# A change to a kernel

A Trainium2 kernel in raw Bass. Each change is traced through the code before it is run; then its result is given, and at the end why.

## The inputs

From the reference program:

~~~python
D_MODEL = 1024
BATCH = 1
SEQ = 1024
DEPTH = 1
HEAD_DIM = 64
BLOCK = 128
NEG_INF = -1e30
A_HEADS = 8
A_KV_HEADS = 2
A_WINDOW = 128
B_HEADS = 8
B_PATTERNS = ((128, 1), (512, 4), (2048, 16))
C_HEADS = 8
IDX_HEADS = 4
IDX_DIM = 64
TOPK_MAX = 256
D_HEADS = 8
N_BRANCH = 4
BRANCH_WIDTH = 8 * HEAD_DIM
N_ALIBI_HEADS = A_HEADS + B_HEADS + C_HEADS
D_FF = 2816
CONV_WIDTH = 3
LN_EPS = 1e-5
DEEPNORM_ALPHA = (2 * DEPTH) ** 0.25
DEEPNORM_BETA = (8 * DEPTH) ** -0.25
IN_SPLIT_SIZES = (
    A_HEADS * HEAD_DIM, A_KV_HEADS * HEAD_DIM, A_KV_HEADS * HEAD_DIM,
    B_HEADS * HEAD_DIM, B_HEADS * HEAD_DIM, B_HEADS * HEAD_DIM,
    C_HEADS * HEAD_DIM, HEAD_DIM, HEAD_DIM, IDX_HEADS * IDX_DIM, IDX_DIM, IDX_HEADS,
    D_HEADS * HEAD_DIM, D_HEADS * HEAD_DIM, D_HEADS * HEAD_DIM, D_HEADS,
)
IN_WIDTH = sum(IN_SPLIT_SIZES)
kernel_name = "hybrid_gated_parallel_mixer_deepnorm"
_drawn_inputs = setup_inputs
def setup_inputs(seed: int = 0) -> dict:
    key = jax.random.key(seed)
    ks = jax.random.split(key, 17)
    nrm = lambda k, shape, scale: jax.random.normal(k, shape, jnp.float32) * scale
    return {
        "x": nrm(ks[0], (BATCH, SEQ, D_MODEL), 1.0),
        "w_in": nrm(ks[1], (DEPTH, D_MODEL, IN_WIDTH), D_MODEL ** -0.5),
        "b_forget": jnp.linspace(1.0, 6.0, D_HEADS, dtype=jnp.float32)[None] + nrm(ks[2], (DEPTH, D_HEADS), 0.1),
        "sinks": nrm(ks[3], (DEPTH, A_HEADS), 0.5),
        "w_branch": nrm(ks[4], (DEPTH, N_BRANCH, BRANCH_WIDTH, D_MODEL), BRANCH_WIDTH ** -0.5),
        "w_gate": nrm(ks[5], (DEPTH, D_MODEL, N_BRANCH * D_MODEL), D_MODEL ** -0.5),
        "b_gate": nrm(ks[6], (DEPTH, N_BRANCH * D_MODEL), 0.1),
        "w_out": nrm(ks[7], (DEPTH, D_MODEL, D_MODEL), DEEPNORM_BETA * D_MODEL ** -0.5),
        "ln1_g": 1.0 + nrm(ks[8], (DEPTH, D_MODEL), 0.02),
        "ln1_b": nrm(ks[9], (DEPTH, D_MODEL), 0.02),
        "w_up": nrm(ks[10], (DEPTH, D_MODEL, D_FF), D_MODEL ** -0.5),
        "w_ffn_gate": nrm(ks[11], (DEPTH, D_MODEL, D_FF), D_MODEL ** -0.5),
        "conv_w": nrm(ks[12], (DEPTH, CONV_WIDTH, D_FF), CONV_WIDTH ** -0.5),
        "conv_b": nrm(ks[13], (DEPTH, D_FF), 0.02),
        "w_down": nrm(ks[14], (DEPTH, D_FF, D_MODEL), DEEPNORM_BETA * D_FF ** -0.5),
        "ln2_g": 1.0 + nrm(ks[15], (DEPTH, D_MODEL), 0.02),
        "ln2_b": nrm(ks[16], (DEPTH, D_MODEL), 0.02),
    }
def setup_inputs(seed=0):
    import zlib
    import numpy as np
    out = dict(_drawn_inputs(seed))
    spreads = {}
    factors = {'sinks': 6.62,
     'b_gate': 7.101,
     'ln1_g': 2.854,
     'ln1_b': 2.708,
     'conv_b': 8.0,
     'ln2_g': 2.863,
     'ln2_b': 2.858}
    for name, (base, spread) in spreads.items():
        noise = np.random.default_rng([zlib.crc32(name.encode()), seed]).standard_normal(out[name].shape)
        drawn = base * np.exp(spread * noise) if base else spread * noise
        out[name] = jnp.asarray(drawn.astype(out[name].dtype))
    for name, factor in factors.items():
        out[name] = (out[name] * factor).astype(out[name].dtype)
    return out
~~~

## The kernel

This version passes the check below. Parts that the changes do not touch are left out, as marked.

~~~python
import math
from contextlib import ExitStack
import numpy as np
import concourse.bass as bass
from concourse import mybir
F32 = mybir.dt.float32
F32R = mybir.dt.float32r
BF16 = mybir.dt.bfloat16
U32 = mybir.dt.uint32
U8 = mybir.dt.uint8
ALU = mybir.AluOpType
ACT = mybir.ActivationFunctionType
P = 128
D_MODEL = 1024
SEQ = 1024
NTOK = SEQ // P
NKT = D_MODEL // P
HALF = 512
HD = 64
HEADS = 8
BRANCH_WIDTH = HEADS * HD
IDX_HEADS = 4
TOPK = 256
D_FF = 2816
NFF = D_FF // P
NCONV = 3
H_SLOTS = 8
# ... lines 28 to 30 left out
A, B, C, D = range(4)
# ... lines 32 to 38 left out
SLOPES = {A: SLOPE[0::3], B: SLOPE[1::3], C: SLOPE[2::3]}
SCALE = HD ** -0.5
IW_ROW = HD + HEADS
DIST0 = SEQ - P
FIRST_TOPK = TOPK // P
# ... lines 44 to 49 left out
PT_SLOTS = 3
# ... lines 51 to 61 left out
    def next(self, k=1):
        self.n += k
        return self.n
# ... lines 65 to 87 left out
BANK_OF = [sorted(set(_banks), key=_banks.index).index(g) for g in _banks]
# ... lines 89 to 91 left out
    return br in (B, D) or (br, pr) == (A, 0)
# ... lines 93 to 109 left out
    elif br in (B, D):
# ... lines 111 to 127 left out
    if br in (B, D):
        return g == 1 or (pr < PAIRS - 1 and g in (7, 18))
    return g == 3 and (br, pr) != (C, 0)
def topk_at(br, g):
    return {B: (4, 5, 7, 8, 9, 12, 16, 18, 20), A: (1, 3, 8)}.get(br, ()).count(g)
def steps():
    out = [("x",), ("ik_f_iw",), ("iq", 0), ("iq", 1), ("iw",), ("scores",)]
    for nb, br in enumerate(BRANCH_ORDER):
        if br == C:
# ... lines 137 to 144 stand in the diff
        out += [("v_c",)] if br == C else [("v", br, 0)]
        out += [("attn", br, pr) for pr in range(PAIRS)]
        out += [("osplit", br), ("merge", br, nb == 0)]
    out += [("outproj",), ("up",), ("down",)]
# ... lines 149 to 155 left out
def build_layer(nc, x, w_in, b_forget, sinks, w_branch, w_gate, b_gate, w_out, ln1_g, ln1_b,
# ... lines 157 to 159 left out
    def sem(name):
        return ctx.enter_context(nc.semaphore(name))
    def sb(name, shape, dt=F32, scope=ctx):
        return scope.enter_context(nc.sbuf_tensor(name, shape, dt))
    with ctx:
        act_hi = sb("act_hi", [P, NKT, SEQ], F32R)
        act_lo = sb("act_lo", [P, NKT, SEQ], F32R)
# ... lines 167 to 171 left out
        gate_bias = sb("gate_bias", [P, 4 * NKT])
        convw = sb("convw", [P, NCONV, NFF])
        convb = sb("convb", [P, NFF])
# ... lines 175 to 177 left out
        heads = sb("heads", [P, 8, SEQ], F32R, mixer)
        o_t = sb("o_t", [P, 4, SEQ], F32, mixer)
        score = sb("score", [P, SC_COLS], F32, mixer)
        prob = sb("prob", [P, 3, SEQ], F32, mixer)
        pt_hi = sb("pt_hi", [P, PT_SLOTS, HALF], F32R, mixer)
        pt_lo = sb("pt_lo", [P, PT_SLOTS, HALF], F32R, mixer)
# ... lines 184 to 186 left out
        o_top = sb("o_top", [P, HALF], F32, mixer)
        ident_b = sb("ident_b", [P, P], BF16, mixer)
        causal_b = sb("causal_b", [P, P], BF16, mixer)
        causal_neg = sb("causal_neg", [P, P], F32, mixer)
        iw_t = sb("iw_t", [P, NTOK, IDX_HEADS], F32, mixer)
        forget = sb("forget", [P, 1], F32, mixer)
# ... lines 193 to 198 stand in the diff
        gelu_s = sb("gelu_s", [P, SEQ], F32, ffn)
        ffn.close()
        projection = ExitStack()
        wo_late = sb("wo_late", [P, 2, 4, D_MODEL], F32R, projection)
        wo_early = sb("wo_early", [P, 2, 4, D_MODEL], F32R, projection)
# ... lines 204 to 206 left out
        pair = [ctx.enter_context(nc.psum_tensor(f"pair{k}", [P, 1024], F32)) for k in range(2)]
        chunk2 = ctx.enter_context(nc.psum_tensor("chunk2", [P, 1024], F32))
        obank2 = ctx.enter_context(nc.psum_tensor("obank2", [P, 1024], F32))
        chunk = [chunk2[:, 0:HALF], chunk2[:, HALF:1024]]
        obank = [obank2[:, 0:HALF], obank2[:, HALF:1024]]
        c_dram = nc.dram_tensor("c_forget", [HEADS, SEQ], F32, kind="Internal").ap()
        x_loaded = [sem(f"x_loaded{t}") for t in range(NTOK)]
        params_loaded = sem("params_loaded")
        late_params = sem("late_params")
        ident_ready = sem("ident_ready")
        consts_ready = sem("consts_ready")
        raw_loaded = [sem(f"raw_loaded{k}") for k in range(2)]
        hi_ready = sem("hi_ready")
        lo_ready = sem("lo_ready")
        down_used = sem("down_used")
        pair_full = [sem(f"pair_full{k}") for k in range(2)]
        pair_free = [sem(f"pair_free{k}") for k in range(2)]
        q_placed = sem("q_placed")
# ... lines 225 to 230 stand in the diff
        obank_free = sem("obank_free")
        act_part = sem("act_part")
        vec_step = sem("vec_step")
        act_step = sem("act_step")
        pool_step = sem("pool_step")
        exp_done = sem("exp_done")
        rsum_ready = sem("rsum_ready")
        prob_ready = sem("prob_ready")
        pv_used = sem("pv_used")
        vec_part = sem("vec_part")
        c_ready = sem("c_ready")
        c_stored = sem("c_stored")
        c_bias = [sem(f"c_bias{k}") for k in range(2)]
        bias_used = sem("bias_used")
        split_done = sem("split_done")
        ln_loaded = sem("ln_loaded")
        out_ready = sem("out_ready")
        scaled = sem("scaled")
        out_shifted = sem("out_shifted")
        out_stored = sem("out_stored")
        block = ctx.enter_context(nc.Block())
        junk = {where: free.bitcast(U8).rearrange("p (s x) -> p s x", s=2) for where, free in
                (("merge", o_top[:, :]), (B, mid[:, 6, 0:HALF]), (A, prob[:, 0, HALF:SEQ]))}
        v_view = heads[:, 6:8, :].rearrange("p s x -> p (s x)").rearrange(
            "p (t h c) -> p t h c", h=2, c=P)
# ... lines 256 to 261 stand in the diff
        ring_list = []
        split_order = []
        tile_released = []
        def ln_stat(t):
# ... lines 266 to 284 left out
        def half_cols(h):
            return slice(h * HALF, (h + 1) * HALF)
# ... lines 287 to 295 left out
        def w_tile(src, c0, cols, kt=NKT):
# ... lines 297 to 340 left out
        for step in STEPS:
# ... lines 342 to 350 left out
        def split_into(part, g):
            kt, cols, k_out = ring_list[g]
            return (w_hi, w_lo)[part][:, split_index[g] % 2, 0:kt * cols] if k_out is None else wo_tile(part, k_out)
        @block.tensor
        def _(pe):
            ring, chunks, obanks, pvs = Tally(), Tally(), Tally(), Tally()
            tiles, halves, splits, probs = (Tally(), Tally()), Tally(), Tally(), Tally()
# ... lines 358 to 364 stand in the diff
                u = chunks.next() - 1
                if u >= 2:
                    pe.wait_ge(chunk_free, u - 1)
                return chunk[u % 2]
            def weights(kt, cols):
                g = ring.next() - 1
                pe.wait_ge(hi_ready, g + 1)
                pe.wait_ge(lo_ready, g + 1)
                n = split_index[g]
                return ring_view(w_hi, n, kt, cols), ring_view(w_lo, n, kt, cols)
# ... lines 375 to 377 left out
            def project_parts(tile, x_hi, x_lo, kt=NKT, cols=P, arriving=False):
                hi, lo = weights(kt, cols)
                dst = next_pair(tile)
                use = tiles[tile].n
                for s in range(0, SEQ, HALF):
                    for k in range(kt):
                        if arriving and s == 0:
                            pe.wait_ge(split_done, splits.next())
                        for n, (w, a) in enumerate(((hi, x_hi), (hi, x_lo), (lo, x_hi))):
                            last = nc.tensor.matmul(dst[0:cols, s:s + HALF], w[:, k, :], a[:, k, s:s + HALF],
                                                    start=(k == 0 and n == 0), stop=(k == kt - 1 and n == 2))
                        if k % 2 == 1 and (s == 0 or k < kt - 1):
                            yield
                last.then_inc(pair_full[tile], 1)
                tile_released.append((pair_full[tile], use))
            def project_halves():
                hi, lo = weights(NKT, P)
                for s in (0, HALF):
# ... lines 396 to 398 left out
                    for k in range(NKT):
                        for n, (w, a) in enumerate(((hi, act_hi), (hi, act_lo), (lo, act_hi))):
                            last = nc.tensor.matmul(pair[1][:, s:s + HALF], w[:, k, :], a[:, k, s:s + HALF],
                                                    start=(k == 0 and n == 0), stop=(k == NKT - 1 and n == 2))
                        if k == NKT - 1:
                            last.then_inc(half_full, 1)
# ... lines 405 to 410 stand in the diff
                        between(1)
                    t = next_chunk()
                    for j in range(4):
                        last = nc.tensor.transpose(t[:, j * P:(j + 1) * P],
                                                   src[:, (4 * c + j) * P:(4 * c + j + 1) * P], ident[:])
                    last.then_inc(chunk_full, 1)
            def stacked_scores(tile, q, k_hi, k_lo, n, mask_at=None, at=0, beside=0):
                dst = next_pair(tile, beside)[:, at:SEQ]
                for s, m in pieces(n):
                    masked = mask_at is not None and s <= mask_at < s + m
                    nc.tensor.matmul(dst[:, s:s + m], q, k_hi[:, s:s + m], start=True, stop=False)
                    last = nc.tensor.matmul(dst[:, s:s + m], q, k_lo[:, s:s + m], start=False, stop=not masked)
                    if masked:
                        last = nc.tensor.matmul(dst[:, mask_at:mask_at + P], ident_b[:], causal_b[:],
                                                start=False, stop=True)
                last.then_inc(pair_full[tile], 1)
            def scores(br, pr, u):
                h, e, i, k0, n = units_of(br, pr)[u]
                kv = {A: h // 4, C: 0}.get(br, e)
                stacked_scores(0, heads[:, e, i * P:(i + 1) * P],
                               heads[:, 2 + 2 * kv, k0 * P:k0 * P + n], heads[:, 3 + 2 * kv, k0 * P:k0 * P + n],
                               n, i * P if br == D else None, score_at(br, u), scores_beside(br, pr, u))
            def attention(br, pr, filler):
# ... lines 434 to 436 left out
                def transposes(j, c):
# ... lines 438 to 441 left out
                    for kb, halves in group_chunks(br, j)[c]:
                        for w in halves:
                            s = (kb - units[2 * j + w][3]) * P
                            last = nc.tensor.transpose(t[:, at:at + P], prob_slot(br, 2 * j + w)[:, s:s + P], ident[:])
                            at += P
                    last.then_inc(chunk_full, 1)
                def values(j, c):
# ... lines 449 to 455 left out
                    slot = (pvs.next() - 1) % PT_SLOTS
                    pe.wait_ge(chunk_free, chunk_base[j] + c + 1)
                    at = 0
                    for b, (kb, halves) in enumerate(chunks_of[c]):
# ... lines 460 to 463 left out
                        for w, part in enumerate((pt_hi, pt_lo)):
                            last = nc.tensor.matmul(obank[BANK_OF[j] % 2][:, q0:q0 + width], v,
# ... lines 466 to 469 left out
                    if c < len(chunks_of) - 1 or not BANK_EDGE[j][1]:
                        last.then_inc(pv_used, 1)
                    else:
                        last.then_inc(obank_full, 1)
                def fill(parts):
                    for _ in range(parts):
                        next(filler, None)
                chunk_base = chunk_bases(br, pr, chunks.n)
                if (br, pr) == (C, 0):
                    fill(2)
                    scores(br, pr, 0)
                    scores(br, pr, 1)
                if pr == 0:
                    scores(br, pr, 2)
# ... lines 484 to 493 stand in the diff
                    fill(2)
                for g in range(len(stream) + 2):
                    j, c = stream[g] if g < len(stream) else (NGROUPS, 1)
                    for p, u in asked(br, pr, g):
# ... lines 498 to 505 left out
                    if g == 2:
                        pe.wait_ge(chunk_free, chunk_base[1])
# ... lines 508 to 524 left out
            for at, step in enumerate(STEPS):
                kind = step[0]
                if kind == "x":
                    first = []
                    for t in range(NTOK):
                        pe.wait_ge(x_loaded[t], 16)
                        for c in range(2):
                            dst = next_chunk()
                            for j in range(4):
                                k = 4 * c + j
                                last = nc.tensor.transpose(dst[:, j * P:(j + 1) * P],
                                                           mid[:, t, k * P:(k + 1) * P], ident[:])
                            last.then_inc(chunk_full, 1)
                        if t == NTOK // 2 - 1:
                            pe.wait_ge(chunk_free, chunks.n)
# ... lines 540 to 543 left out
                    pe.wait_ge(chunk_free, chunks.n)
                    for tile in first:
                        for _part in tile:
                            pass
                    early.update((at + 1, at + 2))
# ... lines 549 to 556 stand in the diff
                        next(tile)
                    scores(step[1], step[2], 0)
                    next(tile)
                    next(tile)
                    scores(step[1], step[2], 1)
                    for _part in tile:
                        pass
                elif kind == "kv_c":
                    project(1, act_hi, act_lo)
                elif kind == "iw":
                    pe.wait_ge(pair_free[0], tiles[0].n - 1)
                    transpose_tokens(staged)
                elif kind == "v_c":
# ... lines 570 to 583 stand in the diff
                    for dt in range(1, NKT):
                        project(gate_tile(dt), act_hi, act_lo)
                        if step[1] == D and dt >= 4:
                            skip_wo_tile()
                        project(branch_tile(dt - 1), o_hi, o_lo, kt=O_TILES, arriving=dt == 1)
                    project(branch_tile(NKT - 1), o_hi, o_lo, kt=O_TILES)
                elif kind == "outproj":
                    for _k in range(4, NKT):
                        skip_wo_tile()
                    def transpose_x1(t):
                        pe.wait_ge(split_done, merged + NKT + t + 1)
                        for c in range(2):
                            dst = next_chunk()
                            for j in range(4):
                                k = 4 * c + j
                                last = nc.tensor.transpose(dst[:, j * P:(j + 1) * P],
                                                           mid[:, t, k * P:(k + 1) * P], ident[:])
                            last.then_inc(chunk_full, 1)
                    merged = splits.n
                    for t in range(NTOK):
                        dst = next_pair((t + 1) % 2)
                        for k in range(NKT):
# ... lines 606 to 609 left out
                            for m, (a, w) in enumerate(((act_hi, 0), (act_hi, 1), (act_lo, 0))):
                                for s in (0, HALF):
                                    last = nc.tensor.matmul(dst[:, s:s + HALF], a[:, k, t * P:(t + 1) * P],
# ... lines 613 to 632 left out
                elif kind == "down":
                    banks = [pair[1], pair[0], chunk2, obank2]
                    for half in range(2):
# ... lines 636 to 640 left out
                        for t, k in order:
# ... lines 642 to 654 left out
                            hi, lo = rows[k]
                            slot = (half * NFF + k) % H_SLOTS
                            for s in (0, HALF):
                                for m, (l, r) in enumerate(((h_hi, hi), (h_hi, lo), (h_lo, hi))):
                                    last = nc.tensor.matmul(banks[t][:, s:s + HALF],
# ... lines 660 to 672 left out
        def _(sp):
            ring = Tally()
            def load_weights(source):
                dram, kt, cols, _k = source
                g = ring.next() - 1
                if g >= 2:
                    sp.wait_ge(lo_ready, g - 1)
# ... lines 680 to 685 left out
            for t in range(NTOK):
# ... lines 687 to 689 left out
                sp.dma_start(mid[:, t, :], x[0, t * P:(t + 1) * P, :]).then_inc(x_loaded[t], 16)
            def forget_bias(h):
                if h == 0:
                    sp.wait_ge(c_stored, 16)
                sp.wait_ge(bias_used, h + 1)
                sp.dma_start((bias, dist)[h % 2][:, :], c_dram[h].partition_broadcast(P)
                             ).then_inc(c_bias[h % 2], 16)
            for step in STEPS[3:]:
                late = step[0] == "attn" and step[1] == D and 0 < step[2] < PAIRS - 1
                for n, source in enumerate(ring_sources(step)):
# ... lines 700 to 705 stand in the diff
                if step[0] == "attn" and step[1] == D:
                    if step[2] < PAIRS - 1:
                        forget_bias(2 * step[2] + 2)
                    else:
                        forget_bias(2 * step[2] + 1)
                if step[0] == "outproj":
                    for t in range(NTOK):
                        sp.wait_ge(split_done, O_SPLITS + t + 1)
                        sp.dma_start(mid[:, t, :], x[0, t * P:(t + 1) * P, :]).then_inc(x_loaded[t], 16)
            for t in range(NTOK):
                if 4 <= t < NTOK - 1:
                    sp.wait_ge(out_shifted, t - 3)
                else:
                    sp.wait_ge(out_ready, min(t + 1, 5))
                sp.dma_start(out[0, t * P:(t + 1) * P, :], mid[:, t, :]).then_inc(out_stored, 16)
            sp.wait_ge(out_stored, 16 * NTOK)
        @block.scalar
        def _(act):
            ring, chunks, obanks, pts, vparts = Tally(), Tally(), Tally(), Tally(), Tally()
            tiles, halves, staged_at = (Tally(), Tally()), Tally(), {}
# ... lines 726 to 737 left out
            def ahead():
                if ring.n < len(ring_list):
                    split_weights()
# ... lines 741 to 743 left out
            def pair_in(k):
                act.wait_ge(pair_full[k], tiles[k].next())
                return pair[k]
# ... lines 747 to 753 left out
            def part(dst, src, func=ACT.Copy, **kw):
                nc.scalar.activation(dst, src, func, **kw).then_inc(act_part, 1)
# ... lines 756 to 780 left out
            def q_hi(br, pr, e, src, cols=slice(0, SEQ)):
                part(heads[0:HD, e, cols], src, scale=q_scale(br, 2 * pr + e))
            def k_hi(e, src, rows=(0, 1), cols=slice(0, SEQ)):
                for r in rows:
                    part(heads[r * HD:(r + 1) * HD, 2 + 2 * e, cols], src)
# ... lines 786 to 859 left out
            for step in STEPS:
                kind = step[0]
                if kind == "x":
                    for t in range(NTOK):
                        if t == 3:
                            split_weights(2)
                        for c in range(2):
                            src = chunk_in()
                            part(act_hi[:, 4 * c:4 * c + 4, t * P:(t + 1) * P],
                                 src.rearrange("p (k t) -> p k t", k=4))
# ... lines 870 to 894 stand in the diff
                        act.wait_ge(vec_part, vparts.next())
                        nc.scalar.activation(prob[rows, 0, :], prob[rows, 0, :], ACT.Exp, scale=-1.0
                                             ).then_inc(act_step, 1)
                        act.wait_ge(act_step, 1)
# ... lines 899 to 932 stand in the diff
                    act.wait_ge(obank_free, obanks.n)
                    part(o_hi[:, O_TILES - 1, :], o_t[:, O_TILES - 1, :])
                elif kind == "merge":
                    first = split_index[ring.n - 1] - 1
                    for dt in range(NKT):
                        src = pair_in(gate_tile(dt))
                        ahead_of(first + max(2 * dt - 1, 0) + 2)
                        if step[2] and dt == 0:
                            act.wait_ge(late_params, 16 * (2 + NCONV))
                        if dt >= 2:
                            act.wait_ge(pair_free[1], tiles[1].n)
# ... lines 944 to 956 left out
                elif kind == "outproj":
                    for k in range(NKT):
                        act.wait_ge(pair_free[branch_tile(k)], tiles[branch_tile(k)].n - (k < NKT - 2))
# ... lines 960 to 1066 left out
        def _(dve):
# ... lines 1068 to 1074 left out
            def pair_in(k):
                dve.wait_ge(pair_full[k], tiles[k].next())
                return pair[k]
# ... lines 1078 to 1084 left out
            def act_wrote():
                dve.wait_ge(act_part, parts.next())
# ... lines 1087 to 1124 left out
            def topk_distances():
# ... lines 1126 to 1128 left out
                for i in range(FIRST_TOPK, NTOK):
# ... lines 1130 to 1143 left out
                    yield
                    own(nc.vector.scalar_tensor_tensor(left, s, limit[:, b:b + 1], left, ALU.is_lt, ALU.add))
                    yield
                    own(nc.vector.scalar_tensor_tensor(s, left, HUGE, dist[:, DIST0 - i * P:SEQ], ALU.mult, ALU.max))
                    yield
# ... lines 1149 to 1167 stand in the diff
                if HEAD_EDGE[u][0]:
                    dve.wait_ge(pair_free[0], tiles[0].n)
                    if br == A and e == 0 and pr > 0:
                        for head in range(2):
# ... lines 1172 to 1174 left out
                scale = 1.0
# ... lines 1176 to 1181 left out
                else:
                    scale = SLOPES[C][h]
                    add = dist_a[:, 2 * P - n:2 * P] if i < FIRST_TOPK else score[:, SC_OFF[i]:SC_OFF[i] + n]
                src = pair_in(0)[:, score_at(br, u):SEQ]
                nc.vector.tensor_tensor_reduce(
                    out=prob_slot(br, u)[:, 0:n], in0=src[:, 0:n], in1=add, scale=scale,
                    scalar=sink_neg[:, h:h + 1] if br == A else 3e38, op0=ALU.add, op1=ALU.min,
                    accum_out=att_stat(0, u)).then_inc(pair_free[0], 1)
                if br == D and HEAD_EDGE[u][1]:
                    dve.wait_ge(pair_free[0], tiles[0].n)
# ... lines 1192 to 1197 left out
            def q_lo(br, pr, e, src, cols=slice(0, SEQ)):
                act_wrote()
                return nc.vector.scalar_tensor_tensor(
                    heads[HD:P, e, cols], src, q_scale(br, 2 * pr + e),
                    heads[0:HD, e, cols].bitcast(F32), ALU.mult, ALU.subtract)
            def k_lo(e, src, rows=(0, 1), cols=slice(0, SEQ)):
                for r in rows:
                    last = lo_part(heads[r * HD:(r + 1) * HD, 3 + 2 * e, cols], src,
                                   heads[r * HD:(r + 1) * HD, 2 + 2 * e, cols], len(rows) if r == rows[0] else 0)
                return last
            def place(br, pr, what, h):
# ... lines 1209 to 1212 left out
                elif what == "q0" and br in (A, C):
                    ins = q_lo(br, pr, 0, half_in(h)[0:HD, :], half_cols(h))
# ... lines 1215 to 1307 left out
            def lo_part(dst, src, hi, waits=1):
                for _ in range(waits):
                    act_wrote()
                return nc.vector.scalar_tensor_tensor(dst, src, 1.0, hi.bitcast(F32), ALU.mult, ALU.subtract)
# ... lines 1312 to 1342 left out
            def topk_parts(parts, where):
                topk_where[0] = where
                if where == "merge" and obanks.n:
                    dve.wait_ge(obank_free, obanks.n)
# ... lines 1347 to 1349 left out
            for step in STEPS:
# ... lines 1351 to 1353 left out
                if kind == "kv_c":
                    topk_parts(10 ** 6, "merge")
                    own(nc.vector.tensor_copy(dist_a[:], dist[:, SEQ - 2 * P:SEQ]))
                if kind == "x":
                    for t in range(NTOK):
                        for c in range(2):
                            src = chunk_in()
# ... lines 1361 to 1371 stand in the diff
                elif kind == "iq":
# ... lines 1373 to 1385 stand in the diff
                    k_lo(1, src[HD:P, :]).then_inc(pair_free[k], 1)
# ... lines 1387 to 1395 stand in the diff
                        forget_sums()
                elif kind in ("iw", "v_c"):
                    for c in range(2):
                        t = chunk_in().rearrange("p (t c) -> p t c", c=P)
                        b = slice(4 * c, 4 * c + 4)
                        if kind == "v_c":
# ... lines 1402 to 1407 stand in the diff
                            make_bias(step[1], step[2], e)
# ... lines 1409 to 1435 stand in the diff
                    for k in range(2, O_TILES):
                        lo_part(o_lo[:, k, :], o_t[:, k, :], o_hi[:, k, :], k - 2).then_inc(split_done, 1)
                elif kind == "merge":
                    def gated(dt):
                        gate, tile = prob[:, dt % 2, :], branch_tile(dt)
                        src = pair_in(tile)
                        if step[2]:
                            nc.vector.tensor_tensor(mid[:, dt, :], src[:, :], gate, ALU.mult).then_inc(pair_free[tile], 1)
                        else:
                            own(nc.vector.tensor_tensor(gate, src[:, :], gate, ALU.mult))
                            nc.vector.scalar_tensor_tensor(mid[:, dt, :], mid[:, dt, :], 1.0, gate, ALU.mult, ALU.add
                                                           ).then_inc(pair_free[tile], 1)
                    for dt in range(NKT):
                        tiles[gate_tile(dt)].next()
                        act_wrote()
                        signal(gate_tile(dt)).then_inc(pair_free[gate_tile(dt)], 1)
                        if step[1] == D and dt == NKT - 1:
                            for k in range(4):
                                lo_part(act_lo[:, k, :], mid[:, k, :], act_hi[:, k, :]).then_inc(split_done, 1)
# ... lines 1455 to 1494 left out
                elif kind == "down":
                    banks = [pair[1], pair[0], chunk2, obank2]
                    def residual(t):
# ... lines 1498 to 1506 left out
                        nc.vector.scalar_tensor_tensor(mid[:, t, :], mid[:, t, :], ALPHA, banks[t % 4][:, :],
                                                       ALU.mult, ALU.add).then_inc(free, k)
                        dve.wait_ge(free, (tiles[1], tiles[0], chunks, obanks)[t % 4].n)
# ... lines 1510 to 1527 left out
                            ln_scale(t - 2, 2).then_inc(scaled, 1)
                    own(ln_scale(NTOK - 1, 2))
                    ln_shift(NTOK - 1, 2).then_inc(out_ready, 1)
def bank_closes(br, j, c):
# ... lines 1532 to 1538 stand in the diff
        for j, c in chunk_stream(step[1]):
            if not bank_closes(step[1], j, c):
                pv += 1
                out.append(("pv", pv))
            else:
# ... lines 1544 to 1548 left out
def kernel(**inputs):
# ... lines 1550 to 1553 left out
    for name in _INS:
        a = np.ascontiguousarray(inputs[name])
        arrays[f"in_{name}"] = a
        args.append(nc.dram_tensor(f"in_{name}", a.shape, mybir.dt.from_np(a.dtype), kind="ExternalInput").ap())
    args.append(nc.dram_tensor("layer_out", (1, SEQ, D_MODEL), F32, kind="ExternalOutput").ap())
# ... lines 1559 to 1561 left out
~~~

## The check

Each version is built for the chip and then run in the instruction-level simulator with its race detector on. The run must end, and the outputs must be finite and agree with the reference within bounds. A version can fail by a data race, a semaphore race, a deadlock, NaN or inf, wrong values, a read of memory that it has not written, or a refusal by the build. The simulator fills memory that was never written with NaN and refuses most reads of bytes that still belong to an earlier tile.

## Change 1, to the kernel above

~~~diff
--- before.py
+++ after.py
@@ -137,8 +137,6 @@
             out += [("kv_c",)]
         if br == A:
             out += [("k", A, 0)]
-        if br == B:
-            out += [("lncount",)]
         out += [("q", br, 0)]
         if br in (B, D):
             out += [("k", br, 0)]
@@ -193,6 +191,10 @@
         sink = sb("sink", [P, HEADS], F32, mixer)
         sink_neg = sb("sink_neg", [P, HEADS], F32, mixer)
         mixer.close()
+        indexer = ExitStack()
+        sb("heads_of_pair", [P, 8, SEQ], F32R, indexer)
+        iq_t = sb("iq_t", [P, 4, SEQ], F32R, indexer)
+        indexer.close()
         ffn = ExitStack()
         h_t = sb("h_t", [P, NFF, SEQ], F32, ffn)
         conv_s = sb("conv_s", [P, SEQ], F32, ffn)
@@ -225,6 +227,7 @@
         k_placed = sem("k_placed")
         half_full = sem("half_full")
         half_free = sem("half_free")
+        relu_done = sem("relu_done")
         chunk_full = sem("chunk_full")
         chunk_free = sem("chunk_free")
         obank_full = sem("obank_full")
@@ -256,6 +259,8 @@
         v_view1 = heads[:, 6:8, :].rearrange("p s x -> p (s x)")[:, 0:NTOK * P].rearrange(
             "p (t c) -> p t c", c=P)
         staged = prob[:, 2, :]
+        ik_hi = pt_hi[:, 0:2, :].rearrange("p s x -> p (s x)")
+        ik_lo = pt_lo[:, 0:2, :].rearrange("p s x -> p (s x)")
         def stage(br):
             return {B: mid[:, 3, :], D: score[:, 3 * SEQ:4 * SEQ]}.get(br, staged)
         o_hi, o_lo = heads[:, 0:4, :], heads[:, 4:8, :]
@@ -358,7 +363,7 @@
             queries, keys = Tally(), Tally()
             def next_pair(k, beside=0):
                 u = tiles[k].next() - 1 - beside
-                if u >= 1:
+                if u >= 1 and beside <= 1:
                     pe.wait_ge(pair_free[k], u)
                 return pair[k]
             def next_chunk():
@@ -405,6 +410,27 @@
                         if k % 2 == 1:
                             yield
                     tile_released.extend([(half_full, u + 1)] * (s > 0))
+            def project_banks(banks, full):
+                hi, lo = weights(NKT, P)
+                for s in range(2):
+                    for k in range(NKT):
+                        for n, (w, a) in enumerate(((hi, act_hi), (hi, act_lo), (lo, act_hi))):
+                            last = nc.tensor.matmul(banks[s], w[:, k, :], a[:, k, half_cols(s)],
+                                                    start=(k == 0 and n == 0), stop=(k == NKT - 1 and n == 2))
+                        if k == NKT - 1:
+                            last.then_inc(full, 1)
+                        if k % 2 == 1:
+                            yield
+            def first_projections():
+                yield from project_parts(1, act_hi, act_lo)
+                yield True
+                pe.wait_ge(chunk_free, chunks.n)
+                chunks.next(2)
+                yield from project_banks(chunk, chunk_full)
+                tile_released.append((chunk_full, chunks.n))
+                obanks.next(2)
+                yield from project_banks(obank, obank_full)
+                tile_released.append((obank_full, obanks.n))
             def transpose_tokens(src, between=None):
                 for c in range(2):
                     if c == 1 and between is not None:
@@ -484,10 +510,14 @@
                     scores(br, pr, 3)
                 if beside_v(br, pr):
                     staged_all = (pair_free[1], tiles[1].n) if pr == 0 else (half_free, halves.n)
+                    if (br, pr) == (B, 0):
+                        staged_all = obank_free, obanks.n
+                        fill(1)
                     transposes(0, 0)
                     if pr == 0:
                         pe.wait_ge(*staged_all)
-                    fill(1)
+                    if (br, pr) != (B, 0):
+                        fill(1)
                     pe.wait_ge(*staged_all)
                     transpose_tokens(stage(br), fill)
                 else:
@@ -549,8 +579,14 @@
                 elif kind == "iq":
                     if at not in early:
                         project(0, act_hi, act_lo)
-                elif kind in ("q", "k"):
+                elif kind in ("q", "k") and step[1] != B:
                     project(role[kind, step[1]], act_hi, act_lo)
+                elif step == ("v", B, 0):
+                    pe.wait_ge(pair_free[0], tiles[0].n)
+                    pe.wait_ge(pair_free[1], tiles[1].n)
+                    pe.wait_ge(chunk_free, chunks.n)
+                    scores(B, 0, 0)
+                    scores(B, 0, 1)
                 elif kind == "v":
                     tile = project_parts(1, act_hi, act_lo)
                     for _part in range(NKT // 2 + 1):
@@ -570,14 +606,19 @@
                     pe.wait_ge(pair_free[1], tiles[1].n)
                     transpose_tokens(staged)
                 elif kind == "scores":
+                    tiles_of_b = first_projections()
+                    next(tiles_of_b)
+                    next(tiles_of_b)
                     pe.wait_ge(consts_ready, 1)
-                    pe.wait_ge(chunk_free, chunks.n)
                     pe.wait_ge(pair_free[0], tiles[0].n)
-                    pe.wait_ge(pair_free[1], tiles[1].n)
                     for i in range(FIRST_TOPK, NTOK):
                         for h in range(IDX_HEADS):
-                            stacked_scores((h + 1) % 2, heads[:, (0, 1, 4, 5)[h], i * P:(i + 1) * P],
-                                           heads[:, 2, :], heads[:, 3, :], (i + 1) * P)
+                            n = IDX_HEADS * (i - FIRST_TOPK) + h
+                            if n >= 1:
+                                pe.wait_ge(relu_done, n)
+                            stacked_scores(0, iq_t[:, h, i * P:(i + 1) * P], ik_hi, ik_lo, (i + 1) * P,
+                                           beside=n + 1)
+                            next(tiles_of_b, None)
                 elif kind == "attn":
                     attention(step[1], step[2], filler_of(step[1], step[2]))
                 elif kind == "merge":
@@ -700,6 +741,14 @@
                     if n == 1 and late:
                         forget_bias(2 * step[2] + 1)
                     load_weights(source)
+                if step == ("attn", B, 0):
+                    sp.dma_start(gate_bias[:, :], b_gate[0].rearrange("(c p) -> p c", p=P),
+                                 allow_slow_non_contiguous=True).then_inc(late_params, 16)
+                    sp.dma_start(convb[:, :], conv_b[0].rearrange("(c p) -> p c", p=P),
+                                 allow_slow_non_contiguous=True).then_inc(late_params, 16)
+                    for j in range(NCONV):
+                        sp.dma_start(convw[:, j, :], conv_w[0, j].rearrange("(c p) -> p c", p=P),
+                                     allow_slow_non_contiguous=True).then_inc(late_params, 16)
                 if step == ("v", D, 0):
                     forget_bias(0)
                     forget_bias(1)
@@ -870,25 +919,26 @@
                 elif kind == "iq":
                     src = pair_in(1 - step[1])
                     for e in range(2):
-                        part(heads[0:HD, (0, 4)[step[1]] + e, :], src[e * HD:(e + 1) * HD, :], scale=SCALE)
+                        part(iq_t[0:HD, 2 * step[1] + e, :], src[e * HD:(e + 1) * HD, :], scale=SCALE)
                     ahead()
                     if step[1] == 0:
                         act.wait_ge(c_ready, 1)
                         act.dma_start(c_dram, prob[HD:HD + HEADS, 0, :]).then_inc(c_stored, 16)
-                elif kind == "q":
-                    src = pair_in(step[1] in (B, D))
+                elif kind == "q" and step[1] != B:
+                    src = pair_in(step[1] == D)
                     for e in range(2):
                         q_hi(step[1], step[2], e, src[e * HD:(e + 1) * HD, :])
                     ahead()
-                elif kind == "k":
+                elif kind == "k" and step[1] != B:
                     src = pair_in(step[1] == A)
                     for e in range(2):
                         k_hi(e, src[e * HD:(e + 1) * HD, :])
                     ahead()
                 elif kind in ("ik_f_iw", "kv_c"):
                     src = pair_in(kind == "kv_c")
+                    hi = ik_hi if kind == "ik_f_iw" else heads[:, 2, :]
                     for r in range(2):
-                        part(heads[r * HD:(r + 1) * HD, 2, :], src[0:HD, :])
+                        part(hi[r * HD:(r + 1) * HD, :], src[0:HD, :])
                     ahead()
                     if kind == "ik_f_iw":
                         rows = slice(HD, HD + HEADS)
@@ -899,34 +949,38 @@
                         part(prob[rows, 0, :], prob[rows, 0, :], ACT.Ln, bias=1.0)
                 elif kind == "iw":
                     chunks.next(2)
-                    act.dma_start(gate_bias[:, :], b_gate[0].rearrange("(c p) -> p c", p=P),
-                                  allow_slow_non_contiguous=True).then_inc(late_params, 16)
-                    act.dma_start(convb[:, :], conv_b[0].rearrange("(c p) -> p c", p=P),
-                                  allow_slow_non_contiguous=True).then_inc(late_params, 16)
-                    for j in range(NCONV):
-                        act.dma_start(convw[:, j, :], conv_w[0, j].rearrange("(c p) -> p c", p=P),
-                                      allow_slow_non_contiguous=True).then_inc(late_params, 16)
                 elif kind == "v_c":
                     for c in range(2):
                         t = chunk_in().rearrange("p (t c) -> p t c", c=P)
                         part(v_view1[:, 4 * c:4 * c + 4, 0:HD], t[:, :, HD:P])
                 elif kind == "v":
-                    tiles[1].next()
+                    if step[1] != B:
+                        tiles[1].next()
                     for u in range(2):
                         exps(step[1], step[2], u)
                 elif kind == "scores":
-                    n_s = 0
                     for i in range(FIRST_TOPK, NTOK):
                         n = (i + 1) * P
                         for h in range(IDX_HEADS):
-                            k = (h + 1) % 2
-                            src = pair_in(k)
-                            if n_s < 2:
+                            unit = IDX_HEADS * (i - FIRST_TOPK) + h
+                            src = pair_in(0)
+                            if unit < 2:
                                 act.wait_ge(c_stored, 16)
                             else:
-                                act.wait_ge(pair_free[k], tiles[k].n - 1)
-                            part(prob[:, n_s % 2, 0:n], src[:, 0:n], ACT.Relu)
-                            n_s += 1
+                                act.wait_ge(pair_free[0], tiles[0].n - 2)
+                            nc.scalar.activation(prob[:, unit % 2, 0:n], src[:, 0:n], ACT.Relu).then_inc(relu_done, 1)
+                            if unit in (8, 9):
+                                q = pair_in(1) if unit == 8 else q
+                                e = unit - 8
+                                q_hi(B, 0, e, q[e * HD:(e + 1) * HD, :])
+                            elif unit in (16, 17):
+                                if unit == 16:
+                                    act.wait_ge(chunk_full, chunks.next(2))
+                                e = unit - 16
+                                k_hi(e, chunk2[e * HD:(e + 1) * HD, :])
+                            elif unit in (10, 18):
+                                ahead()
+                    obanks.next(2)
                 elif kind == "attn":
                     attention(step[1], step[2])
                 elif kind == "osplit":
@@ -1149,19 +1203,30 @@
             def ln_counts():
                 count, tmp, di = mid[:, 0, :], mid[:, 1, :], mid[:, 2, :].bitcast(U32)
                 own(nc.vector.tensor_scalar(mid[:, 3, :], dist[:], 4096.0, None, ALU.min))
+                yield
                 own(nc.vector.tensor_copy(di, mid[:, 3, :]))
+                yield
                 own(nc.vector.tensor_scalar(count, dist[:], 128.0, None, ALU.is_le))
+                yield
                 for window, dil in ((512, 4), (2048, 16)):
                     own(nc.vector.tensor_scalar(tmp.bitcast(U32), di, dil - 1, None, ALU.bitwise_and))
+                    yield
                     own(nc.vector.tensor_copy(mid[:, 4, :], tmp.bitcast(U32)))
+                    yield
                     own(nc.vector.tensor_scalar(mid[:, 4, :], mid[:, 4, :], 0.0, None, ALU.is_equal))
+                    yield
                     own(nc.vector.scalar_tensor_tensor(tmp, dist[:], float(window), mid[:, 4, :],
                                                        ALU.is_le, ALU.mult))
+                    yield
                     own(nc.vector.tensor_tensor(count, count, tmp, ALU.add))
+                    yield
                 own(nc.vector.tensor_scalar(tmp, count, 0.0, HUGE, ALU.is_equal, ALU.mult))
+                yield
                 for c in (2, 3):
                     own(nc.vector.tensor_scalar(mid[:, 4, :], count, float(c), -math.log(c), ALU.is_equal, ALU.mult))
+                    yield
                     own(nc.vector.tensor_tensor(tmp, tmp, mid[:, 4, :], ALU.add))
+                    yield
             def biased(br, pr, u):
                 units = units_of(br, pr)
                 h, e, i, k0, n = units[u]
@@ -1361,11 +1426,11 @@
                             k = slice(4 * c, 4 * c + 4)
                             lo_part(act_lo[:, k, t * P:(t + 1) * P], src.rearrange("p (k t) -> p k t", k=4),
                                     act_hi[:, k, t * P:(t + 1) * P]).then_inc(chunk_free, 1)
-                elif kind == "q":
+                elif kind == "q" and step[1] != B:
                     if step == ("q", D, 0):
                         dve.wait_ge(pair_free[0], tiles[0].n)
                         signal().then_inc(bias_used, 2)
-                    k = step[1] in (B, D)
+                    k = step[1] == D
                     src = pair_in(k)
                     q_lo(step[1], step[2], 0, src[0:HD, :])
                     q_lo(step[1], step[2], 1, src[HD:P, :]).then_inc(pair_free[k], 1)
@@ -1373,13 +1438,12 @@
                     k = 1 - step[1]
                     src = pair_in(k)
                     for e in range(2):
-                        slot = (0, 4)[step[1]] + e
                         act_wrote()
                         last = nc.vector.scalar_tensor_tensor(
-                            heads[HD:P, slot, :], src[e * HD:(e + 1) * HD, :], SCALE,
-                            heads[0:HD, slot, :].bitcast(F32), ALU.mult, ALU.subtract)
+                            iq_t[HD:P, 2 * step[1] + e, :], src[e * HD:(e + 1) * HD, :], SCALE,
+                            iq_t[0:HD, 2 * step[1] + e, :].bitcast(F32), ALU.mult, ALU.subtract)
                     last.then_inc(pair_free[k], 1)
-                elif kind == "k":
+                elif kind == "k" and step[1] != B:
                     k = step[1] == A
                     src = pair_in(k)
                     k_lo(0, src[0:HD, :])
@@ -1387,9 +1451,9 @@
                 elif kind in ("ik_f_iw", "kv_c"):
                     k = kind == "kv_c"
                     src = pair_in(k)
+                    hi, lo = (heads[:, 2, :], heads[:, 3, :]) if k else (ik_hi, ik_lo)
                     for r in range(2):
-                        lo_part(heads[r * HD:(r + 1) * HD, 3, :], src[0:HD, :],
-                                heads[r * HD:(r + 1) * HD, 2, :], 2 * (1 - r))
+                        lo_part(lo[r * HD:(r + 1) * HD, :], src[0:HD, :], hi[r * HD:(r + 1) * HD, :], 2 * (1 - r))
                     nc.vector.tensor_copy(staged, src[:, :]).then_inc(pair_free[k], 1)
                     if kind == "ik_f_iw":
                         dve.wait_ge(pair_free[k], tiles[k].n)
@@ -1402,6 +1466,7 @@
                             lo_part(v_view1[:, b, HD:P], t[:, :, HD:P], v_view1[:, b, 0:HD]).then_inc(chunk_free, 1)
                         else:
                             nc.vector.tensor_copy(iw_t[:, b, :], t[:, :, IW_ROW:IW_ROW + IDX_HEADS]).then_inc(chunk_free, 1)
+                    dve.wait_ge(chunk_free, chunks.n)
                 elif kind == "v":
                     if step[1] != D:
                         for e in range(2):
@@ -1409,27 +1474,49 @@
                     for u in range(2):
                         biased(step[1], step[2], u)
                     inverse(step[1], 0)
-                    src = pair_in(1)
-                    nc.vector.tensor_copy(stage(step[1]), src[:, :]).then_inc(pair_free[1], 1)
+                    if step[1] == B:
+                        dve.wait_ge(obank_full, obanks.next())
+                        nc.vector.tensor_copy(stage(B)[:, half_cols(1)], obank[1]).then_inc(obank_free, 1)
+                    else:
+                        src = pair_in(1)
+                        nc.vector.tensor_copy(stage(step[1]), src[:, :]).then_inc(pair_free[1], 1)
                 elif kind == "scores":
+                    counts = ln_counts()
                     for i in range(FIRST_TOPK, NTOK):
                         n = (i + 1) * P
                         s = score[:, SC_OFF[i]:SC_OFF[i] + n]
                         for h in range(IDX_HEADS):
-                            k = (h + 1) % 2
-                            pair_in(k)
-                            act_wrote()
-                            r = prob[:, h % 2, 0:n]
+                            unit = IDX_HEADS * (i - FIRST_TOPK) + h
+                            tiles[0].next()
+                            dve.wait_ge(relu_done, unit + 1)
+                            r = prob[:, unit % 2, 0:n]
                             w = iw_t[:, i, h:h + 1]
                             if h == 0:
                                 ins = nc.vector.tensor_scalar(s, r, w, None, ALU.mult)
                             else:
                                 ins = nc.vector.scalar_tensor_tensor(s, r, w, s, ALU.mult, ALU.add)
-                            ins.then_inc(pair_free[k], 1)
-                            dve.wait_ge(pair_free[k], tiles[k].n)
+                            ins.then_inc(pair_free[0], 1)
+                            dve.wait_ge(pair_free[0], tiles[0].n)
+                            if unit in (8, 9):
+                                q = pair_in(1) if unit == 8 else q
+                                e = unit - 8
+                                ins = q_lo(B, 0, e, q[e * HD:(e + 1) * HD, :])
+                                if e == 1:
+                                    ins.then_inc(pair_free[1], 1)
+                            elif unit in (16, 17):
+                                if unit == 16:
+                                    dve.wait_ge(chunk_full, chunks.next(2))
+                                e = unit - 16
+                                ins = k_lo(e, chunk2[e * HD:(e + 1) * HD, :])
+                                if e == 1:
+                                    ins.then_inc(chunk_free, 2)
+                            else:
+                                next(counts, None)
                         own(nc.vector.tensor_tensor(s[:, n - P:n], s[:, n - P:n], causal_neg[:], ALU.add))
-                elif kind == "lncount":
-                    ln_counts()
+                    for _part in counts:
+                        pass
+                    dve.wait_ge(obank_full, obanks.next())
+                    nc.vector.tensor_copy(stage(B)[:, half_cols(0)], obank[0]).then_inc(obank_free, 1)
                 elif kind == "attn":
                     attention(step[1], step[2])
                 elif kind == "osplit":
@@ -1532,7 +1619,7 @@
     return BANK_EDGE[j][1] and c == len(group_chunks(br, j)) - 1
 def released_chunks():
     out = []
-    pv = banks = 0
+    pv, banks = 0, 2
     for step in steps():
         if step[0] != "attn":
             continue
~~~

### Trace

1. The hunks, in order.
   - `steps()` loses `("lncount",)`.
   - A closed stack `indexer` places `heads_of_pair` (32 KiB per partition) and `iq_t` (16 KiB) over the closed mixer area.
   - Semaphore `relu_done` is new. `ik_hi`/`ik_lo` are views of `pt_hi`/`pt_lo` slots 0 and 1.
   - `next_pair` skips its wait for `beside > 1`.
   - `project_banks` and `first_projections` are new: q of B to `pair[1]`, k to `chunk`, v to `obank`.
   - `attention` on the tensor queue changes its `staged_all` wait and the place of `fill(1)` for (B, 0).
   - The tensor queue's q, k and v steps skip B; B's v step waits and issues two scores.
   - The scores step runs all 24 units on `pair[0]`, paced by `relu_done`.
   - The five `late_params` DMAs move from ACT to SP.
   - ACT and DVE: iq goes to `iq_t`, ik to the views, q and k of B are split inside scores, and v comes from `obank`.
   - `ln_counts` becomes a generator. The `iw`/`v_c` step gets a DVE wait. `released_chunks` starts `banks` at 2.

2. Memory of `iq_t`. `heads` is `[P, 8, SEQ]` and `o_t` is `[P, 4, SEQ]`, so 32 KiB plus 16 KiB match the two new tensors, if `heads` is the first tensor of `mixer`. Lines 175 to 177 are left out, so that start is not visible. If it holds, `iq_t` lies exactly on `o_t`. Does anyone need `o_t` before the scores end? Its printed users are those of the output split, after attention. No space is added, since the stack closes inside the larger mixer extent.

3. Memory of `ik_hi`. It is `pt_hi[:, 0:2, :]` flattened, 2 × 512 = 1024 columns, contiguous. ACT writes both row halves and DVE writes `ik_lo` after two `act_wrote` waits. The first later write to `pt_hi` is in B's attention, from a transposed chunk; its `chunk_full` is raised after every scores matmul on the same queue, and the Trainium skill's tensor engine page says matmuls complete in program order. That orders the overwrite.

4. First reads of the scores operands. `iq` 0 uses pair 1 and `iq` 1 uses pair 0. `next(tiles_of_b)` enters `project_parts(1)`, whose `next_pair(1)` waits for the previous tile of pair 1, covering `iq_t` slots 0 and 1. `pe.wait_ge(pair_free[0], tiles[0].n)` covers slots 2 and 3, and ik before them. The removed `pair_free[1]` wait is therefore still present in effect. The removed `chunk_free` wait returns inside `first_projections`, before the chunk banks are written.

5. The `pair[0]` pacing. Unit 0 has `beside=1`, a harmless old wait. Unit 1 waits `relu_done >= 1`: ACT has finished reading unit 0. Unit 23 waits for 23. The skipped `pair_free` wait concerns DVE, which reads `prob` here, not `pair[0]`.
   ACT at unit 2 holds tally T+3 and waits `pair_free[0] >= T+1`, unit 0's release, before rewriting `prob[:, 0]`. Unit 23 waits for unit 21. Both slots are safe. Units 0 and 1 keep the `c_stored` wait.
   DVE waits `relu_done >= unit + 1`, then releases and waits for its own accumulation.

6. The generator by hand. `project_parts` yields four times at s=0 and three at s=512; the eighth `next` raises `pair_full[1]`. Two calls precede the loop, so this falls in unit 5. Calls 9 to 16 (units 6 to 13) do the chunk banks, raising `chunk_full` twice. Calls 17 to 24 (units 14 to 21) do `obank`. Call 25 (unit 22) appends the last `tile_released`. Everything is finished before unit 23.
   Ring order is q, k, v, and the appended releases name `pair_full[1]`, `chunks.n` and `obanks.n` = 2, matching one increment for q and two each for k and v.

7. Could the weights deadlock this? On the printed calls, q is split in iq 0 and k in iq 1. The v tile is split by `ahead()` in unit 10 and needs q's release, from unit 5. PE first wants v after the scores of unit 14, which need only relu 13. The `ahead()` of unit 18 needs the k release, from unit 13. Each dependency points backward. `split_weights` and its low-half writer are left out, but the number of calls equals the former q and k calls.

8. Splitting q and k. ACT takes `pair_in(1)` in unit 8, after unit 5's increment. It issues one part in each of units 8 and 9; DVE consumes one `act_wrote` in each. In 16 and 17 ACT issues two parts each and DVE's `k_lo` waits two each. Relu left `act_part` on both sides, so tallies agree. Bank meeting: DVE on rows 0:64 of `pair[1]` may overlap ACT on rows 64:128, which are different quadrants. DVE reaches its rows only after the ACT part on them ended, and the same holds for `chunk2`. Releases are `pair_free[1]` by 1 and `chunk_free` by 2, equal to the PE tallies. `heads` has no earlier reader now, because iq and ik live elsewhere.

9. `ln_counts`. Yields: 3, plus 2 × 5, plus 1, plus 2 × 2 = 18, and 20 units advance it; the drain loop covers any rest. Each instruction is in `own`. It reads `dist` first after `relu_done >= 1`, which stands behind PE's `consts_ready` wait; whether that signal covers `dist` lies in left-out lines. It writes `mid[:, 0:5]`, whose x data PE transposed long before. Does the v staging collide in `mid[:, 3, :]`? The reader is `tensor_copy(di, ...)`, the second instruction, and the staging copy comes after the drained generator.

10. v of B. DVE waits `obank_full` 1, copies `obank[0]` to half 0, later waits 2 and copies `obank[1]` to half 1. While it reads bank 0, PE does not write `obank[0]`. PE waits `obank_free >= 2` before `transpose_tokens(stage(B), fill)`; both halves are then in. ACT calls `obanks.next(2)`, DVE takes one twice, PE takes two, and `released_chunks` starts at 2. An offset of two keeps the parity of `BANK_OF[j] % 2`; PE's own bank wait is in left-out lines but uses that tally.

11. The early `fill(1)` in (B, 0) may write `pair[1]`. The last reader of `pair[1]` is q of B, and the B v step has `pe.wait_ge(pair_free[1], tiles[1].n)`. Its weight is the one split in unit 18. The same step waits for `pair_free[0]` and all of `chunk_free`, so `scores(B, 0, 0)` sees finished q and k halves. ACT skips `tiles[1].next()` for B, matching a v that no longer uses pair 1.

12. Parameters. SP issues five DMAs of 16 at `("attn", B, 0)`, sum 80 = 16 × (2 + 3). ACT waits for 80 at the first merge. The order q, k, v of B in the ring requires B to be the first branch, so this merge follows B's attention and SP does not depend on it. The added DVE wait after `iw` guards `iw_t` before its use as a scalar operand. In `v_c` it waits only for DVE's own increments.

13. Weighing. No fault is met on the printed lines. The riskiest new access is PE's overwrite of single-buffered `pair[0]` with the `pair_free` wait bypassed, closed by `pe.wait_ge(relu_done, n)`. Next is `iq_t` over the mixer area, which depends on an unseen start and on unseen early users of `o_t`. The forecast is a pass, with the remaining risk in the left-out low-half splitter, constants and bank waits.

Verdict before the run: it passes the check (chance of passing: 80 in 100).

### Result

The version passed the check. It also gave the right result on a Trainium2 chip.

## Why change 1 passed

A near version failed with a data race:

~~~text
RaceCondition: Single-core race (core 0)
READ(iw_t) without proper synchronization with prior op WRITE(iw_t) which is DVE instruction #29, but this READ is only synchronized with DVE instructions through #28.
Prior Instruction I-16940 : DVE TensorCopy wait:S[chunk_full]>=17 out=[dt.float32@iw_t_set:[[32, 128], [1, 16]]] in=[dt.float32@chunk2_set+72:[[1024, 128], [128, 4], [1, 4]]]  update:S[chunk_free]++1
[cut]
~~~

From that version to this one:

~~~diff
--- before.py
+++ after.py
@@ -1467,4 +1467,5 @@
                         else:
                             nc.vector.tensor_copy(iw_t[:, b, :], t[:, :, IW_ROW:IW_ROW + IDX_HEADS]).then_inc(chunk_free, 1)
+                    dve.wait_ge(chunk_free, chunks.n)
                 elif kind == "v":
                     if step[1] != D:
~~~

The fragile place is `iw_t`. DVE fills it with two `tensor_copy` instructions that increment `chunk_free`, then reads `iw_t[:, i, h:h + 1]` as a scalar operand in scores.

Before the change, PE's `pe.wait_ge(chunk_free, chunks.n)` stood ahead of every scores matmul, so the chain PE, ACT, DVE brought both copies' completion back to DVE. The change moves that wait into `first_projections`, behind `yield True`. The eighth `next` stops at that yield (unit 5), and the ninth meets the wait after unit 6's scores. Unit 0's `relu_done` therefore proves nothing about `iw_t`.

The added `dve.wait_ge(chunk_free, chunks.n)` restores the order on DVE itself. The near version lacks only that line. Its message names the TensorCopy with `wait:S[chunk_full]>=17`, the first after the sixteen chunks of x. It writes the first 16 values, tiles 0 to 3, and unit 0 reads tile 2. The message does not print the reader; likely it is unit 0's `tensor_scalar`.

The deciding rule comes from the message and the Trainium skill's VectorE page: program order on DVE does not make a read-after-write safe. That page measured a stale per-partition scalar when the reader is the very next DVE instruction and no semaphore stands between; the race detector asks for the wait here whatever the distance.

The trace in hindsight. The forecast was right. Step 12 decided it: the added wait "guards `iw_t` before its use as a scalar operand", exactly what the near version lacks. 

Step 4 follows the removed `chunk_free` wait only to the chunk banks; it does not note that the wait now comes after unit 6's scores and so no longer covers `iw_t`. Step 13 ranks `pair[0]` and `iq_t` as riskiest and leaves this one out.

Recounts agree: `pair_full[1]` in unit 5, the chunk banks in units 6 to 13, `obank` in 14 to 21, 18 yields against 20 advancing units, and 80 for `late_params`.

Steps 2, 7, 9 and 10 rested partly on left-out lines (start of `iq_t`, splitter, `consts_ready`, bank waits); the pass raises no fault there.

To carry over. When a wait on one engine is moved later into a generator, list every buffer whose order ran through it, including a same-engine DVE write later read as a scalar operand, and find a completion wait before each first read.
